# A change to a kernel

A Trainium2 kernel in raw Bass. Each change is traced through the code before it is run; then its result is given, and at the end why.

## The inputs

From the reference program:

~~~python
D_MODEL = 1024
BATCH = 1
SEQ = 1024
DEPTH = 2
D_CONV = 512
CONV_WIDTH = 31
N_HEADS = 8
D_HEAD_OUT = 64
D_ATTN = N_HEADS * D_HEAD_OUT
D_MIX = D_CONV + D_ATTN
Q_LORA = 256
KV_LORA = 128
N_IDX_HEADS = 8
D_IDX = 64
TOPK_MAX = 256
N_BUCKETS = 32
MAX_DISTANCE = 128
Q_BLOCK = 128
EPS = 1e-6
SPLIT_SIZES = (D_CONV, D_CONV, D_CONV, Q_LORA, KV_LORA, D_IDX, N_IDX_HEADS, D_ATTN)
D_IN_PROJ = sum(SPLIT_SIZES)
DEPTH_2 = 1
D_RG = D_MODEL
RG_BLOCK_W = 256
RG_BLOCKS = D_RG // RG_BLOCK_W
CONV_W = 4
RG_C = 8.0
HG_EXPAND = 128
HG_HEADS = D_MODEL // HG_EXPAND
HG_DK = HG_EXPAND
HG_DV = D_MODEL // HG_HEADS
HG_CHUNK = 32
F_MIN = 1e-30
D_FF = 4 * D_MODEL
NORM_EPS = 1e-6
SPLIT_SIZES_2 = (D_RG, D_RG, HG_HEADS * HG_DK, HG_HEADS * HG_DK, HG_HEADS * HG_DV, HG_HEADS * HG_DV, D_MODEL, D_MODEL)
D_IN = sum(SPLIT_SIZES_2)
SPLIT_POINTS = tuple(np.cumsum(SPLIT_SIZES_2)[:-1].tolist())
_drawn_inputs = setup_inputs
def setup_inputs(seed=0):
    out = dict(first_inputs(seed))
    for name, value in second_inputs(seed + 1).items():
        if name != "x":
            out[name + "_2"] = value
    return out
def setup_inputs(seed=0):
    import zlib
    import numpy as np
    out = dict(_drawn_inputs(seed))
    spreads = {}
    factors = {'conv_b': 2.841,
     'conv_ln_b': 3.891,
     'q_norm_g': 3.692,
     'norm_mix_2': 3.859,
     'b_r_2': 55.567,
     'b_i_2': 28.669,
     'hg_norm_2': 23.253,
     'norm_mlp_2': 12.406,
     'norm_final_2': 7.409,
     'conv_b_2': 5.228}
    for name, (base, spread) in spreads.items():
        noise = np.random.default_rng([zlib.crc32(name.encode()), seed]).standard_normal(out[name].shape)
        drawn = base * np.exp(spread * noise) if base else spread * noise
        out[name] = __import__('jax').numpy.asarray(drawn.astype(out[name].dtype))
    for name, factor in factors.items():
        out[name] = (out[name] * factor).astype(out[name].dtype)
    return out
~~~

## The kernel

This version passes the check below. Parts that the changes do not touch are left out, as marked.

~~~python
from contextlib import ExitStack
import concourse.bass as bass
import concourse.mybir as mybir
import numpy as np
F32, BF16, I32 = mybir.dt.float32, mybir.dt.bfloat16, mybir.dt.int32
ALU, ACT, AX = mybir.AluOpType, mybir.ActivationFunctionType, mybir.AxisListType
P = 128
T = 1024
NT = T // P
D = 1024
KT = D // P
LAYERS = 2
NH = 8
TAPS, TAPS_2 = 31, 4
TOPK = 256
EPS = 1e-6
NEG = -3.0e38
# ... lines 18 to 24 stand in the diff
CHUNKS += [(2, f"{c}{b}") for b in range(4) for c in B_CHUNKS]
CHUNKS += [(2, f"o{j}") for j in range(4)]
MLP = [("up", 0)] + [c for j in range(1, 16) for c in (("up", j), ("dn", j - 1))] + [("dn", 15)]
CHUNKS += [(2, f"{c}{j}") for c, j in MLP]
CHUNK_AT = {c: n for n, c in enumerate(CHUNKS)}
VEC = {}
_at = 0
for _name, _n in [("c", 8), ("g_pre", 16), ("conv_w", 2 * 4 * TAPS), ("conv_b", 8), ("ln_g", 8), ("ln_b", 8),
# ... lines 33 to 41 left out
    big = 16 + (np.log(nf / np.float32(16)) / np.float32(np.log(8.0)) * np.float32(16)).astype(np.int32)
# ... lines 43 to 58 left out
def build(nc, ap, events):
    ctx = ExitStack()
    with ctx:
# ... lines 62 to 71 left out
        s_conv_act = ctx.enter_context(nc.semaphore("conv_act"))
        s_conv_dve = ctx.enter_context(nc.semaphore("conv_dve"))
# ... lines 74 to 78 left out
        s_g_out = [ctx.enter_context(nc.semaphore(f"g_out{i}")) for i in range(4)]
        s_gemm = ctx.enter_context(nc.semaphore("gemm"))
        s_gp_in = ctx.enter_context(nc.semaphore("gp_in"))
# ... lines 82 to 100 left out
        s_qt_hi = ctx.enter_context(nc.semaphore("qt_hi"))
        s_qt_lo = ctx.enter_context(nc.semaphore("qt_lo"))
        s_r2 = ctx.enter_context(nc.semaphore("r2"))
        s_read_act = ctx.enter_context(nc.semaphore("read_act"))
# ... lines 105 to 108 left out
        s_rms = ctx.enter_context(nc.semaphore("rms"))
        s_rs_hi = ctx.enter_context(nc.semaphore("rs_hi"))
        s_rs_lo = ctx.enter_context(nc.semaphore("rs_lo"))
# ... lines 112 to 117 stand in the diff
        s_w_in = [ctx.enter_context(nc.semaphore(f"w_in{i}")) for i in range(RING)]
        s_w_split = ctx.enter_context(nc.semaphore("w_split"))
        s_weigh = ctx.enter_context(nc.semaphore("weigh"))
# ... lines 121 to 132 left out
        readers = (s_act_setup, s_conv_act, s_conv_dve, s_dve_setup, s_dve_step, s_gemm, s_hf, s_hgrn_act, s_hgrn_dve, s_latent_act, s_latent_dve, s_lmax, s_ot_lo, s_pt_lo, s_qt_lo, s_read_act, s_relu, s_weigh, s_x_sum, s_x_y, s_y_half, s_y_tok, s_ya)
# ... lines 134 to 136 left out
        def mark(sem, *what, by=1):
            counts[sem.name] = counts.get(sem.name, 0) + by
            assert (sem.name, *what) not in seen, (sem.name, what)
            seen[(sem.name, *what)] = counts[sem.name]
            return by
        def also(sem, *what):
            seen[(sem.name, *what)] = counts[sem.name]
        def when(sem, *what):
            return events[(sem.name, *what)] if events else 1
        con = sb("con", [P, NCON])
        ident, ones, reverse = con[:, 0:128], con[:, 128:256], con[:, 256:384]
# ... lines 148 to 174 left out
        big = [psum("big0", [P, 1024]), psum("big1", [P, 1024])]
# ... lines 176 to 181 left out
        def take(pe, pool, *what):
            n = turns.get(pool, 0) % len(pools[pool])
            turns[pool] = turns.get(pool, 0) + 1
            before = last_use.get((pool, n))
            if before and events:
                sem, value = events[("read", *before)]
                pe.wait_ge(sems[sem], value)
            last_use[(pool, n)] = what
            slot[what] = n
            return pools[pool][n]
        def freed(sem, *what):
            seen[("read", *what)] = (sem.name, counts[sem.name])
        def tile(pool, *what):
            return pools[pool][slot[what]]
# ... lines 196 to 203 left out
        def v_(name, i, n=1):
            return vec[:, VEC[name] + i:VEC[name] + i + n]
        hT = (ht_hi, ht_lo)
        AP_ = ap
        DIAG = [diag[:, 0, :], diag[:, 1, :]]
        TP = T + TAPS - 1
        X_TOK = fl(0, 8192).rearrange("p (t d) -> p t d", t=NT)
        A_CONV = fl(0, 4 * TP).rearrange("p (c t) -> p c t", c=4)
        ACC = fl(4 * TP, 4096).rearrange("p (c t) -> p c t", c=4)
# ... lines 213 to 233 left out
        RBC = fl(at, 1024)
# ... lines 235 to 249 left out
        HFW = fl(at - 256 - 1024, 1024)
        A_CONV_SQ = fl(0, 4096).rearrange("p (c t) -> p c t", c=4)
        LN_T = [bf(4 * TP, 4096).rearrange("p (c t) -> p c t", c=4), bf(4 * TP + 2048, 4096).rearrange("p (c t) -> p c t", c=4)]
        GB = [fl(at - 256 - 1024 - 1024 - 2048 - 4224 - 4096 + 1024 * i, 1024) for i in range(4)]
        cb = RBC.rearrange("p (k m) -> p k m", k=KT)
        GPR = HFW
        GLD = [HFW, RBC]
        def mask_of(tb):
            return causal[:, P:2 * P] if tb == 0 else causal[:, :] if tb == 1 else score[tb]
        def s_(at, n=1):
            return small[:, at:at + n]
        S_SSQ, S_RSTD, S_SSQ2, S_RSTD2, S_GS, S_W, S_NMX, S_SUM, S_RIN = 0, 8, 16, 24, 32, 96, 160, 162, 164
        S_CNT, S_KEEP, S_T, S_C, S_EPS = 168, 176, 184, 240, 248
# ... lines 263 to 286 left out
        FO = [fl(23552, 1024), fl(24576, 1024)]
        JNK = fl(25600, 1024)
        SP8, NSP8, LB, OLB = [SCOL[:, 8 * i:8 * i + 8] for i in range(4)]
# ... lines 290 to 297 stand in the diff
            sp.dma_start(AP_["xs"][l][i * P:(i + 1) * P, :], PB[i % 2]).then_inc(s_x_out[i % 2], mark(s_x_out[i % 2], l, i, by=16))
        @block.sync
        def _(sp):
            def ada(i):
                l, n, k = ADA_PIECES[i]
                if i >= 8:
                    sp.wait_ge(s_ada_used, when(s_ada_used, i - 8))
                sp.dma_start(ADA[:, i % 8, :], AP_["w_ada"][l, k * P:(k + 1) * P, n * 512:(n + 1) * 512]).then_inc(s_ada_in[i % 8], mark(s_ada_in[i % 8], i, by=16))
            def weights(n):
                if n >= RING:
                    sp.wait_ge(s_w_split, when(s_w_split, n - RING))
                sp.dma_start(stage[:, n % RING, :], AP_["w"][n]).then_inc(s_w_in[n % RING], mark(s_w_in[n % RING], n, by=16))
            sp.dma_start(vec[:, :], AP_["vec"]).then_inc(s_vec_in, mark(s_vec_in, by=16))
            for i in range(8):
                ada(i)
            sp.dma_start(hot[:, :], AP_["hot"]).then_inc(s_hot_in, mark(s_hot_in, by=16))
            sp.dma_start(relb[:, :], AP_["rel_bias"]).then_inc(s_relb_in, mark(s_relb_in, by=16))
            for i in range(NT):
                sp.dma_start(X_TOK[:, i, :], AP_["x"][i * P:(i + 1) * P, :]).then_inc(s_x_in[i], mark(s_x_in[i], 0, i, by=16))
                for j in range(3):
                    ada(8 + 3 * i + j)
                if i == 1:
                    sp.dma_start(con[:, :], AP_["con"]).then_inc(s_con_in, mark(s_con_in, by=16))
                if i == 2:
                    sp.wait_ge(s_act_setup, when(s_act_setup, "bias_row"))
                    sp.dma_start(AP_["rb"], bias_row).then_inc(s_rb_out, mark(s_rb_out, by=16))
                if i == 4:
                    sp.wait_ge(s_rb_out, when(s_rb_out))
                    sp.dma_start(TOEP, bass.AP(AP_["rb"].tensor, 0, [[1, P], [384, NH], [1, 2 * P]])).then_inc(s_toep_in, mark(s_toep_in, by=16))
            for n in range(RING):
                weights(n)
            for l in range(LAYERS):
                sp.dma_start(gate_row[:, l, :], AP_["b_gate"][l:l + 1, :].partition_broadcast(P)).then_inc(s_b_gate_in, mark(s_b_gate_in, l, by=16))
# ... lines 331 to 341 stand in the diff
                    sp.wait_ge(s_dve_setup, when(s_dve_setup, "gate_row", 0))
                    sp.dma_start(GPR, AP_["g_post"][1:2, :].partition_broadcast(P)).then_inc(s_gp_in, mark(s_gp_in, 1, by=16))
                for l in range(LAYERS):
                    if n == (l + 1) * len(L_CHUNKS) + 2:
                        for i in range(NT):
# ... lines 347 to 349 left out
                            else:
                                sp.wait_ge(s_weigh, when(s_weigh, "uv", l, NT - 1, NH - 1))
                                sp.wait_ge(s_turn, when(s_turn, "all", l, NT - 1, NH - 1))
                            src = AP_["x"] if l == 0 else AP_["xs"][l - 1]
                            sp.dma_start(PB[i % 2], src[i * P:(i + 1) * P, :]).then_inc(s_x_old[i % 2], mark(s_x_old[i % 2], l, i, by=16))
# ... lines 355 to 357 left out
                if n == CHUNK_AT[(2, "o2")]:
                    sp.wait_ge(s_hgrn_dve, when(s_hgrn_dve, "y2_f", 3, 1))
                    sp.wait_ge(s_hgrn, when(s_hgrn, "o_ss", 3, 1))
                    for i in range(NT):
                        sp.wait_ge(s_x_out[i % 2], when(s_x_out[i % 2], 1, i))
                        sp.dma_start(XR[:, i, :], AP_["xs"][1][i * P:(i + 1) * P, :]).then_inc(s_x_in[i], mark(s_x_in[i], 2, i, by=16))
# ... lines 364 to 366 left out
            sp.dma_start(NF, AP_["norm_final"].partition_broadcast(P)).then_inc(s_nf_in, mark(s_nf_in, by=16))
            for i in range(NT):
                sp.wait_ge(s_fin, when(s_fin, i))
                sp.dma_start(AP_["out"][i * P:(i + 1) * P, :], FO[i % 2]).then_inc(s_out[i % 2], mark(s_out[i % 2], i, by=16))
# ... lines 371 to 373 left out
        def _(pool):
# ... lines 375 to 377 left out
            for n in range(len(CHUNKS)):
# ... lines 379 to 384 left out
                pool.tensor_tensor(w_lo[:, n % RING, :], stage[:, n % RING, :], w_hi[:, n % RING, :], ALU.subtract).then_inc(s_w_split, mark(s_w_split, n))
        @block.tensor
        def _(pe):
# ... lines 388 to 399 left out
            def ada_cols(l):
                g = take(pe, "big", "ada", l)
                for n in range(4):
                    for k in range(KT):
                        i = ADA_AT[(l, n, k)]
                        pe.wait_ge(s_ada_in[i % 8], when(s_ada_in[i % 8], i))
                        for q in range(4):
                            ins = pe.matmul(g[:, (n * 4 + q) * 8 + k:(n * 4 + q) * 8 + k + 1],
                                            ADA[:, i % 8, q * P:(q + 1) * P], s_(S_C + k),
                                            start=True, stop=True)
                        ins.then_inc(s_ada_used, mark(s_ada_used, i))
                also(s_ada_used, "all", "ada", l)
# ... lines 412 to 433 left out
            def gates(l, c):
                pe.wait_ge(s_w_split, when(s_w_split, CHUNK_AT[(l, f"g{c}")]))
                gemm_f(l, f"g{c}", 0, ("g", l, 2 * c))
                gemm_f(l, f"g{c}", 1, ("g", l, 2 * c + 1))
                chunk_used(l, f"g{c}", s_gemm)
# ... lines 439 to 451 left out
            def ones_sum(key, srcs):
                g = take(pe, "big", *key)
                for half in range(2):
                    for j, s in enumerate(srcs):
                        ins = pe.matmul(g[:, half * 512:(half + 1) * 512], ones, s[:, half * 512:(half + 1) * 512],
                                        start=j == 0, stop=j == len(srcs) - 1)
                ins.then_inc(s_gemm, mark(s_gemm, *key))
            def out_proj(l, yT):
                for c in range(4):
                    pe.wait_ge(s_w_split, when(s_w_split, CHUNK_AT[(l, f"o{c}")]))
# ... lines 462 to 474 left out
            pe.matmul(g[0:NH, 0:384], relb[:, :], hot[:, :], start=True, stop=True).then_inc(s_turn, mark(s_turn, "bias"))
            pe.wait_ge(s_act_setup, when(s_act_setup, "c_act"))
            ada_cols(0)
            pe.wait_ge(s_con_in, when(s_con_in))
            for l in range(LAYERS):
                transpose_x(l)
                pe.wait_ge(s_ht_lo, when(s_ht_lo, "all", l))
                for ct in range(4):
                    pe.wait_ge(s_w_split, when(s_w_split, CHUNK_AT[(l, f"u{ct}")]))
                    gemm_f(l, f"u{ct}", 0, ("uv", l, ct))
                    gemm_f(l, f"u{ct}", 1, ("ug", l, ct))
                    chunk_used(l, f"u{ct}", s_gemm)
                pe.wait_ge(s_w_split, when(s_w_split, CHUNK_AT[(l, "cq")]))
                gemm_f(l, "cq", 0, ("cq", l, 0))
                gemm_f(l, "cq", 1, ("cq", l, 1))
                chunk_used(l, "cq", s_gemm)
                pe.wait_ge(s_w_split, when(s_w_split, CHUNK_AT[(l, "kvk")]))
                gemm_f(l, "kvk", 0, ("kv", l))
                gemm_f(l, "kvk", 1, ("ki", l))
                chunk_used(l, "kvk", s_gemm)
                pe.wait_ge(s_latent_act, when(s_latent_act, "cq_sq", l))
                ones_sum(("cqs", l), [SQ[:, 0:1024], SQ[:, 1024:2048]])
# ... lines 497 to 503 stand in the diff
                for tb in range(NT):
                    for k in range(KT):
# ... lines 506 to 512 stand in the diff
                    ins = pe.transpose(g[:, s * P:(s + 1) * P], RAW[:, s * P:(s + 1) * P], ident)
                ins.then_inc(s_gemm, mark(s_gemm, "kvtok", l))
                pe.wait_ge(s_latent_dve, when(s_latent_dve, "cq_lo", l, 1))
                for n in range(4):
                    g = take(pe, "big", "qi", l, n)
                    for half in range(2):
                        for k in range(2):
                            ins = mm3(pe, g[:, half * 512:(half + 1) * 512],
                                      [x[:, 0, k * 512 + n * P:k * 512 + (n + 1) * P] for x in w],
# ... lines 522 to 531 stand in the diff
                    N = (tb + 1) * P
                    for h in range(NH):
                        g = take(pe, "big", "s", l, tb, h)
                        r0 = (h % 2) * 64
                        for c0 in range(0, N, 512):
                            c1 = min(N, c0 + 512)
# ... lines 538 to 543 stand in the diff
                for n in range(4):
                    gemm_f(l, "pw2", n, ("pw2", l, n), rhs=LN_T, kts=4, cw=512)
                chunk_used(l, "pw2", s_gemm)
# ... lines 547 to 553 stand in the diff
                pe.wait_ge(s_w_split, when(s_w_split, CHUNK_AT[(l, "uq")]))
                pe.wait_ge(s_w_split, when(s_w_split, CHUNK_AT[(l, "uv")]))
                uq, uv = chunk(l, "uq", 2), chunk(l, "uv", 1)
                pe.wait_ge(s_latent_dve, when(s_latent_dve, "kvtok_lo", l))
                steps = [(tb, h) for tb in range(NT) for h in range(NH)]
                def queries(tb):
                    g = take(pe, "big", "qt", l, tb)
                    for h in range(NH):
                        for k in range(2):
                            ins = mm3(pe, g[:, h * P:(h + 1) * P], [x[:, k, h * P:(h + 1) * P] for x in uq],
                                      [x[:, k, tb * P:(tb + 1) * P] for x in CQ], k == 0, k == 1)
                    ins.then_inc(s_gemm, mark(s_gemm, "qt", l, tb))
                def logits(tb, h):
                    N = (tb + 1) * P
                    pe.wait_ge(s_qt_lo, when(s_qt_lo, l, tb))
                    g = take(pe, "big", "lg", l, tb, h)
# ... lines 570 to 731 left out
        def _(act):
# ... lines 733 to 749 left out
            for l in range(LAYERS):
# ... lines 751 to 760 left out
                for ct in range(4):
                    act.wait_ge(s_gemm, when(s_gemm, "uv", l, ct))
                    act.activation(A_CONV[:, ct, TAPS - 1:TP], tile("big", "uv", l, ct)[:, :], ACT.Copy).then_inc(s_read_act, mark(s_read_act, "uv", l, ct))
                    freed(s_read_act, "uv", l, ct)
                    act.wait_ge(s_gemm, when(s_gemm, "ug", l, ct))
                    act.activation(ACC[:, ct, :], tile("big", "ug", l, ct)[:, :], ACT.Sigmoid).then_inc(s_read_act, mark(s_read_act, "ug", l, ct))
# ... lines 767 to 769 left out
                for k in range(2):
                    act.wait_ge(s_gemm, when(s_gemm, "cq", l, k))
                    g = tile("big", "cq", l, k)
                    act.activation(CQ_RAW[:, k, :], g[:, :], ACT.Copy).then_inc(s_latent_act, mark(s_latent_act, "cq_raw", l, k))
                    act.activation(SQ[:, k * T:(k + 1) * T], g[:, :], ACT.Square).then_inc(s_latent_act, mark(s_latent_act, "cq_sq", l, k))
# ... lines 775 to 778 left out
                act.activation(RAW, tile("big", "kv", l)[:, :], ACT.Copy).then_inc(s_latent_act, mark(s_latent_act, "kv_raw", l))
                act.activation(HFW, tile("big", "kv", l)[:, :], ACT.Square).then_inc(s_latent_act, mark(s_latent_act, "kv_sq", l))
                freed(s_latent_act, "kv", l)
                act.wait_ge(s_gemm, when(s_gemm, "ki", l))
                act.activation(RB, tile("big", "ki", l)[:, :], ACT.Copy).then_inc(s_latent_act, mark(s_latent_act, "ki_raw", l))
                act.activation(KID[0], tile("big", "ki", l)[:, :], ACT.Copy).then_inc(s_latent_act, mark(s_latent_act, "ki_hi", l))
# ... lines 785 to 787 left out
                act.activation(RB, tile("big", "cqs", l)[:, :], ACT.Sqrt, scale=1.0 / 256, bias=s_(S_EPS)).then_inc(s_latent_act, mark(s_latent_act, "cq_rms", l))
                freed(s_latent_act, "cqs", l)
                act.wait_ge(s_gemm, when(s_gemm, "kvs", l))
                act.activation(SQ[:, 0:T], tile("big", "kvs", l)[:, :], ACT.Sqrt, scale=1.0 / 128, bias=s_(S_EPS)).then_inc(s_latent_act, mark(s_latent_act, "kv_rms", l))
                freed(s_latent_act, "kvs", l)
                if l == 0:
                    act.wait_ge(s_ada_used, when(s_ada_used, 31))
                else:
                    act.wait_ge(s_weigh, when(s_weigh, "uv", l - 1, NT - 1, NH - 1))
                    act.wait_ge(s_xn, when(s_xn, l, NT - 1))
                def gate(ct, buf):
                    act.wait_ge(s_gemm, when(s_gemm, "g", l, ct))
                    act.activation(buf, tile("big", "g", l, ct)[:, :], ACT.Silu).then_inc(s_read_act, mark(s_read_act, "g", l, ct))
                    freed(s_read_act, "g", l, ct)
                    act.wait_ge(s_read_act, when(s_read_act, "g", l, ct))
                    act.dma_start(AP_["gs"][ct], buf).then_inc(s_g_out[ct % 4], mark(s_g_out[ct % 4], l, ct, by=16))
                gate(0, GB[0])
                gate(1, GB[1])
                for k in range(2):
                    act.wait_ge(s_latent_dve, when(s_latent_dve, "cq_n", l, k))
# ... lines 808 to 839 stand in the diff
                    N = (tb + 1) * P
                    act.wait_ge(s_gemm, when(s_gemm, "s", l, tb, h))
                    if i >= 2:
# ... lines 843 to 854 stand in the diff
                    act.activation(ht_hi[:, n, :], GLD[n % 2], ACT.Copy).then_inc(s_conv_act, mark(s_conv_act, "yc_hi", l, n))
                    if n < 2:
                        act.wait_ge(s_conv_dve, when(s_conv_dve, "yc_lo", l, n))
                        act.dma_start(GLD[n % 2], AP_["gs"][n + 2]).then_inc(s_g_in[n % 2], mark(s_g_in[n % 2], l, n + 2, by=16))
                for c in range(2):
                    for tp in range(4):
                        act.wait_ge(s_gemm, when(s_gemm, "yc", l, c, tp))
                        act.activation(X_TOK[:, 2 * tp:2 * tp + 2, c * 512:(c + 1) * 512], tile("big", "yc", l, c, tp)[:, :].rearrange("p (j c) -> p j c", j=2),
                                       ACT.Copy).then_inc(s_y_half, mark(s_y_half, l, c, tp))
                        freed(s_y_half, "yc", l, c, tp)
                steps = [(tb, h) for tb in range(NT) for h in range(NH)]
                n = len(steps)
                act.wait_ge(s_conv_dve, when(s_conv_dve, "yc_lo", l, 3))
                def queries(tb):
# ... lines 869 to 871 left out
                    act.activation(QT[tb % 2][0], tile("big", "qt", l, tb)[:, :].rearrange("p (h t) -> p h t", h=NH), ACT.Copy,
                                   scale=float(P) ** (-0.5)).then_inc(s_qt_hi, mark(s_qt_hi, l, tb))
                queries(0)
                for i in range(n + 7):
                    if i < n and steps[i][1] == 0:
# ... lines 877 to 879 left out
                        else:
                            for ct in range(4):
                                act.wait_ge(s_g_out[ct], when(s_g_out[ct], l, ct + 4))
                        act.dma_start(GR[tb % 2], AP_["gs"][4:8, :, tb * P:(tb + 1) * P].rearrange("c p t -> p c t")).then_inc(s_gr_in[tb % 2], mark(s_gr_in[tb % 2], l, tb, by=16))
                    if 2 <= i < n + 2:
                        tb, h = steps[i - 2]
                        for q0 in range(0, tb + 1, 4):
# ... lines 887 to 890 left out
                            act.activation(PT[h % 2][0][:, q0 * P:(q0 + m) * P], tile("t", "pt", l, tb, h, q0)[:, 0:m * P], ACT.Copy).then_inc(s_pt_hi, mark(s_pt_hi, l, tb, h, q0))
                    if 4 <= i < n + 4:
                        tb, h = steps[i - 4]
                        act.wait_ge(s_weigh, when(s_weigh, "ov", l, tb, h))
                        if i >= 6:
                            act.wait_ge(s_weigh, when(s_weigh, "uv", l, *steps[i - 6]))
                        act.activation(OT[h % 2][0], tile("o", "o", l, i - 1)[:, 0:P], ACT.Copy).then_inc(s_ot_hi, mark(s_ot_hi, l, tb, h))
# ... lines 898 to 922 left out
                act.activation(out, tile("big", *key)[:, :], func, **kw).then_inc(s_read_act, mark(s_read_act, *key))
# ... lines 924 to 942 left out
                    g = tile("big", "f", b, c)
# ... lines 944 to 956 left out
                    act.activation(VT[:, 2 * tp:2 * tp + 2, :], tile("big", "v", b, tp)[:, :].rearrange("p (j c) -> p j c", j=2)[:, :, 0:256], ACT.Copy).then_inc(s_hgrn_act, mark(s_hgrn_act, "v_in", b, tp))
# ... lines 958 to 1047 left out
        def _(dve):
            steps_ = [0]
            def step(ins):
                steps_[0] += 1
                ins.then_inc(s_dve_step, 1)
                dve.wait_ge(s_dve_step, steps_[0])
# ... lines 1054 to 1058 left out
            def ada(l):
                dve.wait_ge(s_ada_used, when(s_ada_used, "all", "ada", l))
                step(dve.tensor_reduce(s_(S_T, 16), tile("big", "ada", l)[:, 0:128].rearrange("p (n k) -> p n k", k=8), AX.X, ALU.add))
                freed_by_step("ada", l)
                step(dve.tensor_tensor(GSL[l], s_(S_T, 16), v_("b_ada", l * 24, 16), ALU.add))
                dve.scalar_tensor_tensor(GSL[l][:, 8:16], GSL[l][:, 8:16], 1.0, v_("g_pre", l * 8, 8), ALU.add, ALU.mult).then_inc(s_dve_setup, mark(s_dve_setup, "gain", l))
            def freed_by_step(*what):
                seen[("read", *what)] = ("dve_step", steps_[0])
            def gate(l):
                dve.wait_ge(s_ada_used, when(s_ada_used, "all", "gate", l))
                dve.wait_ge(s_b_gate_in, when(s_b_gate_in, l))
                dve.wait_ge(s_gp_in, when(s_gp_in, l))
                step(dve.tensor_tensor(gate_row[:, l, :], gate_row[:, l, :], tile("big", "gate", l)[:, :], ALU.add))
                freed_by_step("gate", l)
                dve.tensor_tensor(gate_row[:, l, :], gate_row[:, l, :], GPR, ALU.mult).then_inc(s_dve_setup, mark(s_dve_setup, "gate_row", l))
# ... lines 1074 to 1079 left out
            def ht_part(l):
                for half in range(2):
                    for kp in range(4):
                        dve.wait_ge(s_gemm, when(s_gemm, "hx", l, half, kp))
                        g = tile("big", "hx", l, half, kp)
                        for kk in range(2):
# ... lines 1086 to 1088 left out
                            dve.tensor_scalar(HF[kk], g[:, kk * 512:(kk + 1) * 512], GSL[l][:, 8 + k:9 + k], GSL[l][:, k:k + 1], ALU.mult, ALU.add).then_inc(s_hf, mark(s_hf, l, half, k))
                        freed(s_hf, "hx", l, half, kp)
                        for kk in range(2):
                            k = 2 * kp + kk
                            dve.wait_ge(s_ht_hi, when(s_ht_hi, l, half, k))
                            dve.tensor_tensor(ht_lo[:, k, half * 512:(half + 1) * 512], HF[kk], ht_hi[:, k, half * 512:(half + 1) * 512], ALU.subtract).then_inc(s_ht_lo, mark(s_ht_lo, l, half, k))
# ... lines 1095 to 1098 left out
            for i in range(NT):
                dve.tensor_scalar(X_TOK[:, i, :], X_TOK[:, i, :], s_(S_RSTD2 + i), None, ALU.mult).then_inc(s_xn, mark(s_xn, 0, i))
            ada(0)
            for l in range(LAYERS):
                dve.wait_ge(s_dve_setup, when(s_dve_setup, "gain", l))
                ht_part(l)
                if l == 0:
                    dve.wait_ge(s_act_setup, when(s_act_setup, "toep_hi"))
                    dve.tensor_tensor(toep_lo[:, :, :], TOEP, toep_hi[:, :, :], ALU.subtract).then_inc(s_dve_setup, mark(s_dve_setup, "toep_lo"))
                dve.memset(A_CONV[:, :, 0:TAPS - 1], 0.0).then_inc(s_dve_setup, mark(s_dve_setup, "pad", l))
                dve.wait_ge(s_dve_setup, when(s_dve_setup, "pad", l))
                def latents():
                    dve.wait_ge(s_latent_act, when(s_latent_act, "ki_hi", l))
                    dve.tensor_tensor(KID[1], RB, KID[0], ALU.subtract).then_inc(s_latent_dve, mark(s_latent_dve, "ki_lo", l))
                    dve.wait_ge(s_latent_act, when(s_latent_act, "cq_rms", l))
                    step(dve.reciprocal(RB, RB))
                    for k in range(2):
                        dve.wait_ge(s_latent_act, when(s_latent_act, "cq_raw", l, k))
                        dve.scalar_tensor_tensor(CQ_RAW[:, k, :], CQ_RAW[:, k, :], v_("qg", l * 2 + k), RB, ALU.mult, ALU.mult).then_inc(s_latent_dve, mark(s_latent_dve, "cq_n", l, k))
                    dve.wait_ge(s_latent_act, when(s_latent_act, "kv_rms", l))
                    step(dve.reciprocal(SQ[:, 0:T], SQ[:, 0:T]))
                    dve.scalar_tensor_tensor(RAW, RAW, v_("kvg", l), SQ[:, 0:T], ALU.mult, ALU.mult).then_inc(s_latent_dve, mark(s_latent_dve, "kv_n", l))
                    for k in range(2):
                        dve.wait_ge(s_latent_act, when(s_latent_act, "cq_hi", l, k))
# ... lines 1123 to 1131 stand in the diff
                    step(dve.tensor_scalar(ACC[:, ct, :], A_CONV[:, ct, 0:T], v_("conv_w", w0), v_("conv_b", l * 4 + ct), ALU.mult, ALU.add))
                    for k in range(1, TAPS):
                        ins = dve.scalar_tensor_tensor(ACC[:, ct, :], A_CONV[:, ct, k:k + T], v_("conv_w", w0 + k), ACC[:, ct, :], ALU.mult, ALU.add)
# ... lines 1135 to 1140 stand in the diff
                dve.wait_ge(s_latent_act, when(s_latent_act, "kvtok_hi", l))
                dve.tensor_tensor(KVK[1], tile("big", "kvtok", l)[:, :].rearrange("p (s c) -> p s c", s=NT), KVK[0], ALU.subtract).then_inc(s_latent_dve, mark(s_latent_dve, "kvtok_lo", l))
# ... lines 1143 to 1165 stand in the diff
                for i, (tb, h) in enumerate(steps):
                    N = (tb + 1) * P
                    w = s_(S_W + tb * 8 + h)
                    dve.wait_ge(s_relu, when(s_relu, l, i))
                    if h == 0:
# ... lines 1171 to 1175 left out
                        step(dve.tensor_tensor(score[tb][:, N - P:N], score[tb][:, N - P:N], causal[:, P:2 * P], ALU.add))
                    else:
                        dve.wait_ge(s_acc, when(s_acc, l, i - 1))
                        dve.scalar_tensor_tensor(score[tb], PB[i % 2][:, 0:N], w, score[tb], ALU.mult, ALU.add).then_inc(s_acc, mark(s_acc, l, i))
# ... lines 1180 to 1182 left out
                cnt = s_(S_CNT, nb)
                def count(thr, op=ALU.is_ge):
                    for j, tb in enumerate(TBS):
# ... lines 1186 to 1191 stand in the diff
                        dve.wait_ge(s_g_in[n % 2], when(s_g_in[n % 2], l, n))
                        dve.wait_ge(s_turn, when(s_turn, "wi", l))
                        dve.tensor_tensor(GLD[n % 2], tile("big", "pw2", l, n)[:, :], GLD[n % 2], ALU.mult).then_inc(s_conv_dve, mark(s_conv_dve, "yc", l, n))
                        freed(s_conv_dve, "pw2", l, n)
                        dve.wait_ge(s_conv_act, when(s_conv_act, "yc_hi", l, n))
                        dve.tensor_tensor(ht_lo[:, n, :], GLD[n % 2], ht_hi[:, n, :], ALU.subtract).then_inc(s_conv_dve, mark(s_conv_dve, "yc_lo", l, n))
                    dve.wait_ge(s_conv_dve, when(s_conv_dve, "yc_lo", l, 3))
                    if l == 0:
                        dve.tensor_copy(cb, s_(S_C, 8).unsqueeze(2).broadcast_to((P, 8, P))).then_inc(s_dve_setup, mark(s_dve_setup, "cb"))
                count(lambda j: 0.0)
                step(dve.tensor_scalar(hit, cnt, TOPK - 0.5, None, ALU.is_ge))
                step(dve.tensor_scalar(u, hit, 31, None, ALU.logical_shift_left))
# ... lines 1204 to 1216 stand in the diff
                    count(lambda j: fbits[:, j:j + 1].bitcast(F32))
                    step(dve.tensor_scalar(hit, cnt, TOPK - 0.5, None, ALU.is_ge))
                    step(dve.copy_predicated(u, hit, cand))
                step(dve.tensor_tensor(fbits, u, flip, ALU.bitwise_xor))
                count(lambda j: fbits[:, j:j + 1].bitcast(F32), ALU.is_gt)
                step(dve.tensor_scalar(s_(S_KEEP, nb), cnt, -1.0, TOPK + 0.5, ALU.mult, ALU.add))
                for j, tb in enumerate(TBS):
# ... lines 1224 to 1227 left out
                    step(dve.tensor_tensor_scan(run, eq, eq, 0.0, ALU.add, ALU.max))
                    step(dve.scalar_tensor_tensor(eq, run, s_(S_KEEP + j), eq, ALU.is_le, ALU.mult))
                    step(dve.scalar_tensor_tensor(eq, score[tb], thr, eq, ALU.is_gt, ALU.add))
                    step(dve.tensor_scalar(score[tb], eq, -1.0, -NEG, ALU.add, ALU.mult))
                steps = [(tb, h) for tb in range(NT) for h in range(NH)]
                n = len(steps)
                def queries(tb):
                    dve.wait_ge(s_qt_hi, when(s_qt_hi, l, tb))
                    dve.scalar_tensor_tensor(QT[tb % 2][1], tile("big", "qt", l, tb)[:, :].rearrange("p (h t) -> p h t", h=NH), float(P) ** (-0.5),
                                             QT[tb % 2][0], ALU.mult, ALU.subtract).then_inc(s_qt_lo, mark(s_qt_lo, l, tb))
                    freed(s_qt_lo, "qt", l, tb)
                queries(0)
                for i in range(n + 8):
                    if 1 <= i <= n:
# ... lines 1242 to 1244 left out
                        dve.tensor_scalar(DIAG[h % 2], ident, s_(S_RIN + h % 2), None, ALU.mult).then_inc(s_diag, mark(s_diag, l, tb, h))
                    if i < n:
# ... lines 1247 to 1251 left out
                        dve.tensor_tensor_reduce(PB[h % 2][:, 0:N], tile("big", "lg", l, tb, h)[:, 0:N], mask_of(tb), 1.0, NEG, ALU.add, ALU.max,
                                                 s_(S_NMX + h % 2)).then_inc(s_lmax, mark(s_lmax, l, tb, h))
                        freed(s_lmax, "lg", l, tb, h)
                        dve.wait_ge(s_lmax, when(s_lmax, l, tb, h))
                        dve.tensor_scalar(s_(S_NMX + h % 2), s_(S_NMX + h % 2), -1.0, None, ALU.mult).then_inc(s_nmx, mark(s_nmx, l, tb, h))
# ... lines 1257 to 1296 left out
                        dve.tensor_tensor(y, y, tile("big", "ya", l, c, tp)[:, :].rearrange("p (j c) -> p j c", j=2), ALU.add).then_inc(s_y_tok, mark(s_y_tok, l, c, tp))
# ... lines 1298 to 1458 left out
                    dve.tensor_tensor(x, x, tile("big", "y", 2, c, tp)[:, :].rearrange("p (j c) -> p j c", j=2)[:, :, 0:256], ALU.add).then_inc(s_x_y, mark(s_x_y, c, tp))
# ... lines 1460 to 1479 left out
                        dve.tensor_tensor(XR[:, t, :], XR[:, t, :], tile("big", "dn", j, t)[:, :], ALU.add).then_inc(s_x_sum, mark(s_x_sum, j, t))
# ... lines 1481 to 1502 left out
        for ct in range(4):
# ... lines 1504 to 1559 left out
~~~

## The check

Each version is built for the chip and then run in the instruction-level simulator with its race detector on. The run must end, and the outputs must be finite and agree with the reference within bounds. A version can fail by a data race, a semaphore race, a deadlock, NaN or inf, wrong values, a read of memory that it has not written, or a refusal by the build. The simulator fills memory that was never written with NaN and refuses most reads of bytes that still belong to an earlier tile.

## Change 1, to the kernel above

~~~diff
--- before.py
+++ after.py
@@ -18,7 +18,7 @@
 CH = 2048
 RING = 3
 DC = 512
-L_CHUNKS = ["u0", "u1", "u2", "u3", "cq", "kvk", "g0", "g1", "qi", "g2", "g3", "pw2", "oc0", "oc1",
+L_CHUNKS = ["u0", "u1", "u2", "u3", "cq", "kvk", "g0", "qi", "g1", "g2", "g3", "pw2", "oc0", "oc1",
             "uq", "uv", "oa0", "oa1"]
 B_CHUNKS = ["xa", "f", "q", "v", "ri", "ga", "ma", "gg", "mb"]
 CHUNKS = [(l, c) for l in range(LAYERS) for c in L_CHUNKS]
@@ -112,6 +112,7 @@
         s_sq = ctx.enter_context(nc.semaphore("sq"))
         s_rb_out = ctx.enter_context(nc.semaphore("rb_out"))
         s_toep_in = ctx.enter_context(nc.semaphore("toep_in"))
+        s_tap = ctx.enter_context(nc.semaphore("tap"))
         s_turn = ctx.enter_context(nc.semaphore("turn"))
         s_vec_in = ctx.enter_context(nc.semaphore("vec_in"))
         s_w_hi_split = ctx.enter_context(nc.semaphore("w_hi_split"))
@@ -290,8 +291,8 @@
         units = [("r", 0), ("i", 0), ("r", 1), ("i", 1)] + [(c, n) for c in ("ga", "ma", "gg", "mb") for n in range(2)]
         FINISH = (10, 11)
         hsteps = [(c, st) for c in range(2) for st in ["diag"] + list(range(7)) + ["tr", "ds", "o", "ss"]]
-        ADA_PIECES = [(0, n, k) for n in range(4) for k in range(KT)] + [(0, n, k) for n in (4, 5) for k in range(KT)]
-        ADA_PIECES += [(1, n, k) for n in range(6) for k in range(KT)]
+        ADA_PIECES = [(l, n, k) for l in range(LAYERS) for n in range(4) for k in range(KT)]
+        ADA_PIECES += [(l, n, k) for l in range(LAYERS) for n in (4, 5) for k in range(KT)]
         ADA_AT = {p: i for i, p in enumerate(ADA_PIECES)}
         def x_out(sp, l, i):
             sp.wait_ge(s_xnew, when(s_xnew, l, i))
@@ -331,11 +332,11 @@
             for n in range(RING, len(CHUNKS)):
                 weights(n)
                 if n == CHUNK_AT[(0, "uq")]:
-                    for ct in range(4):
+                    for ct in range(2):
                         sp.wait_ge(s_g_out[ct], when(s_g_out[ct], 0, ct))
                     sp.wait_ge(s_gemm, when(s_gemm, "s", 0, NT - 1, NH - 1))
                     for i in range(32, 96):
-                        if i == 40:
+                        if i == 64:
                             sp.wait_ge(s_conv_dve, when(s_conv_dve, "yc_lo", 0, 3))
                             sp.dma_start(GPR, AP_["g_post"][0:1, :].partition_broadcast(P)).then_inc(s_gp_in, mark(s_gp_in, 0, by=16))
                         ada(i)
@@ -497,7 +498,6 @@
                 pe.wait_ge(s_latent_act, when(s_latent_act, "kv_sq", l))
                 ones_sum(("kvs", l), [HFW])
                 gates(l, 0)
-                gates(l, 1)
                 pe.wait_ge(s_w_split, when(s_w_split, CHUNK_AT[(l, "qi")]))
                 w = chunk(l, "qi", 1)
                 g = take(pe, "t", "wi", l)
@@ -506,7 +506,6 @@
                         ins = mm3(pe, g[:, tb * 8:tb * 8 + 8], [x[:, k, tb * P:(tb + 1) * P] for x in hT],
                                   [x[:, 0, 1024 + k * 8:1024 + k * 8 + 8] for x in w], k == 0, k == KT - 1)
                 ins.then_inc(s_turn, mark(s_turn, "wi", l))
-                gates(l, 2)
                 pe.wait_ge(s_latent_dve, when(s_latent_dve, "kv_n", l))
                 g = take(pe, "big", "kvtok", l)
                 for s in range(NT):
@@ -522,10 +521,6 @@
                                       [x[:, k, half * 512:(half + 1) * 512] for x in CQ], k == 0, k == 1)
                     ins.then_inc(s_gemm, mark(s_gemm, "qi", l, n))
                 chunk_used(l, "qi", s_gemm)
-                pe.wait_ge(s_conv_dve, when(s_conv_dve, "conv", l, 3))
-                ones_sum(("mean", l), [ACC[:, c, :] for c in range(4)])
-                pe.wait_ge(s_conv_act, when(s_conv_act, "ln_sq", l))
-                ones_sum(("var", l), [A_CONV_SQ[:, c, :] for c in range(4)])
                 pe.wait_ge(s_latent_dve, when(s_latent_dve, "ki_lo", l))
                 pe.wait_ge(s_latent_dve, when(s_latent_dve, "qi_lo", l, 3))
                 for tb in range(2, NT):
@@ -538,6 +533,23 @@
                             ins = mm3(pe, g[:, c0:c1], [x[r0:r0 + 64, h // 2, tb * P:(tb + 1) * P] for x in QI],
                                       [x[r0:r0 + 64, c0:c1] for x in KID], True, True)
                         ins.then_inc(s_gemm, mark(s_gemm, "s", l, tb, h))
+                pe.wait_ge(s_conv_dve, when(s_conv_dve, "gated", l))
+                g = take(pe, "big", "conv", l)
+                for k in range(TAPS):
+                    pe.wait_ge(s_tap, when(s_tap, l, k))
+                    for half in range(2):
+                        ins = pe.matmul(g[:, half * 512:(half + 1) * 512], DIAG[k % 2], A_CONV[:, 3, half * 512 + k:half * 512 + k + 512],
+                                        start=k == 0, stop=k == TAPS - 1)
+                    ins.then_inc(s_gemm, mark(s_gemm, "tap", l, k))
+                pe.wait_ge(s_conv_dve, when(s_conv_dve, "conv", l, 2))
+                pe.wait_ge(s_conv_act, when(s_conv_act, "conv", l, 3))
+                ones_sum(("mean", l), [ACC[:, c, :] for c in range(4)])
+                pe.wait_ge(s_conv_act, when(s_conv_act, "ln_sq", l))
+                ones_sum(("var", l), [A_CONV_SQ[:, c, :] for c in range(4)])
+                if l == 0:
+                    ada_cols(1)
+                gates(l, 1)
+                gates(l, 2)
                 gates(l, 3)
                 pe.wait_ge(s_w_split, when(s_w_split, CHUNK_AT[(l, "pw2")]))
                 pe.wait_ge(s_conv_dve, when(s_conv_dve, "ln_lo", l, 3))
@@ -547,7 +559,6 @@
                 if l == 0:
                     pe.wait_ge(s_dve_setup, when(s_dve_setup, "cb"))
                     ada_gate(0)
-                    ada_cols(1)
                     ada_gate(1)
                 pe.wait_ge(s_conv_dve, when(s_conv_dve, "yc_lo", l, 3))
                 out_half(l, "c", [x[:, 0:4, :] for x in hT])
@@ -808,32 +819,13 @@
                     act.activation(CQ[0][:, k, :], CQ_RAW[:, k, :], ACT.Copy).then_inc(s_latent_act, mark(s_latent_act, "cq_hi", l, k))
                 act.wait_ge(s_latent_dve, when(s_latent_dve, "kv_n", l))
                 act.activation(KVT[0], RAW, ACT.Copy).then_inc(s_latent_act, mark(s_latent_act, "kvt_hi", l))
-                gate(2, GB[2])
-                gate(3, GB[3])
-                for ct in (4, 5):
-                    act.wait_ge(s_g_out[ct - 4], when(s_g_out[ct - 4], l, ct - 4))
-                    gate(ct, GLD[ct % 2])
                 act.wait_ge(s_gemm, when(s_gemm, "kvtok", l))
                 act.activation(KVK[0], tile("big", "kvtok", l)[:, :].rearrange("p (s c) -> p s c", s=NT), ACT.Copy).then_inc(s_latent_act, mark(s_latent_act, "kvtok_hi", l))
                 for n in range(4):
                     act.wait_ge(s_gemm, when(s_gemm, "qi", l, n))
-                    for j in range(4):
+                    for j in range(2):
                         act.wait_ge(s_g_out[j], when(s_g_out[j], l, j))
                     act.activation(QI[0][:, n, :], tile("big", "qi", l, n)[:, :], ACT.Copy).then_inc(s_latent_act, mark(s_latent_act, "qi_hi", l, n))
-                for c in range(4):
-                    act.wait_ge(s_conv_dve, when(s_conv_dve, "ln_c", l, c))
-                    act.activation(A_CONV_SQ[:, c, :], ACC[:, c, :], ACT.Square).then_inc(s_conv_act, mark(s_conv_act, "ln_sq", l, c))
-                also(s_conv_act, "ln_sq", l)
-                act.wait_ge(s_gemm, when(s_gemm, "var", l))
-                act.wait_ge(s_g_out[1], when(s_g_out[1], l, 5))
-                act.activation(RBC, tile("big", "var", l)[:, :], ACT.Sqrt, scale=1.0 / DC, bias=s_(S_EPS)).then_inc(s_conv_act, mark(s_conv_act, "ln_rms", l))
-                freed(s_conv_act, "var", l)
-                for c in range(4):
-                    act.wait_ge(s_conv_dve, when(s_conv_dve, "ln_z", l, c))
-                    act.activation(A_CONV_SQ[:, c, :], ACC[:, c, :], ACT.Silu, scale=v_("ln_g", l * 4 + c), bias=v_("ln_b", l * 4 + c)).then_inc(s_conv_act, mark(s_conv_act, "ln_y", l, c))
-                act.wait_ge(s_conv_act, when(s_conv_act, "ln_y", l, 3))
-                for c in range(4):
-                    act.activation(LN_T[0][:, c, :], A_CONV_SQ[:, c, :], ACT.Copy).then_inc(s_conv_act, mark(s_conv_act, "ln_hi", l, c))
                 act.wait_ge(s_latent_dve, when(s_latent_dve, "cq_lo", l, 1))
                 steps = [(tb, h) for tb in TBS for h in range(NH)]
                 for i, (tb, h) in enumerate(steps):
@@ -843,12 +835,36 @@
                         act.wait_ge(s_acc, when(s_acc, l, i - 2))
                     act.activation(PB[i % 2][:, 0:N], tile("big", "s", l, tb, h)[:, 0:N], ACT.Relu).then_inc(s_relu, mark(s_relu, l, i))
                     freed(s_relu, "s", l, tb, h)
-                act.wait_ge(s_conv_dve, when(s_conv_dve, "ln_z", l, 3))
-                for ct in (6, 7):
-                    act.wait_ge(s_g_out[ct - 6], when(s_g_out[ct - 6], l, ct - 2))
-                    gate(ct, GLD[ct % 2])
+                for k in range(TAPS):
+                    if k >= 2:
+                        act.wait_ge(s_gemm, when(s_gemm, "tap", l, k - 2))
+                    act.activation(DIAG[k % 2], ident, ACT.Copy, scale=v_("conv_w", (l * 4 + 3) * TAPS + k)).then_inc(s_tap, mark(s_tap, l, k))
+                act.wait_ge(s_gemm, when(s_gemm, "tap", l, TAPS - 1))
+                act.activation(ACC[:, 3, :], tile("big", "conv", l)[:, :], ACT.Identity, bias=v_("conv_b", l * 4 + 3)).then_inc(s_conv_act, mark(s_conv_act, "conv", l, 3))
+                freed(s_conv_act, "conv", l)
+                for c in range(4):
+                    act.wait_ge(s_conv_dve, when(s_conv_dve, "ln_c", l, c))
+                    act.activation(A_CONV_SQ[:, c, :], ACC[:, c, :], ACT.Square).then_inc(s_conv_act, mark(s_conv_act, "ln_sq", l, c))
+                also(s_conv_act, "ln_sq", l)
+                act.wait_ge(s_gemm, when(s_gemm, "var", l))
+                act.activation(RBC, tile("big", "var", l)[:, :], ACT.Sqrt, scale=1.0 / DC, bias=s_(S_EPS)).then_inc(s_conv_act, mark(s_conv_act, "ln_rms", l))
+                freed(s_conv_act, "var", l)
+                act.wait_ge(s_gemm, when(s_gemm, "kvs", l))
+                gate(2, HFW)
+                act.wait_ge(s_g_out[2], when(s_g_out[2], l, 2))
+                gate(3, HFW)
+                for c in range(4):
+                    act.wait_ge(s_conv_dve, when(s_conv_dve, "ln_z", l, c))
+                    act.activation(A_CONV_SQ[:, c, :], ACC[:, c, :], ACT.Silu, scale=v_("ln_g", l * 4 + c), bias=v_("ln_b", l * 4 + c)).then_inc(s_conv_act, mark(s_conv_act, "ln_y", l, c))
+                act.wait_ge(s_conv_act, when(s_conv_act, "ln_y", l, 3))
+                for c in range(4):
+                    act.activation(LN_T[0][:, c, :], A_CONV_SQ[:, c, :], ACT.Copy).then_inc(s_conv_act, mark(s_conv_act, "ln_hi", l, c))
+                for ct in range(4, 8):
+                    act.wait_ge(s_g_out[(ct - 1) % 4], when(s_g_out[(ct - 1) % 4], l, ct - 1))
+                    gate(ct, HFW)
                 for n in range(2):
-                    act.wait_ge(s_g_out[n + 2], when(s_g_out[n + 2], l, n + 6))
+                    act.wait_ge(s_g_out[3], when(s_g_out[3], l, 7))
+                    act.wait_ge(s_conv_dve, when(s_conv_dve, "ln_z", l, 3))
                     act.dma_start(GLD[n], AP_["gs"][n]).then_inc(s_g_in[n], mark(s_g_in[n], l, n, by=16))
                 for n in range(4):
                     act.wait_ge(s_conv_dve, when(s_conv_dve, "yc", l, n))
@@ -1123,9 +1139,7 @@
                         dve.tensor_tensor(CQ[1][:, k, :], CQ_RAW[:, k, :], CQ[0][:, k, :], ALU.subtract).then_inc(s_latent_dve, mark(s_latent_dve, "cq_lo", l, k))
                     dve.wait_ge(s_latent_act, when(s_latent_act, "kvt_hi", l))
                     dve.tensor_tensor(KVT[1], RAW, KVT[0], ALU.subtract).then_inc(s_latent_dve, mark(s_latent_dve, "kvt_lo", l))
-                for ct in range(4):
-                    if ct == 3:
-                        latents()
+                for ct in range(3):
                     dve.wait_ge(s_read_act, when(s_read_act, "ug", l, ct))
                     step(dve.tensor_tensor(A_CONV[:, ct, TAPS - 1:TP], A_CONV[:, ct, TAPS - 1:TP], ACC[:, ct, :], ALU.mult))
                     w0 = (l * 4 + ct) * TAPS
@@ -1135,6 +1149,9 @@
                         if k < TAPS - 1:
                             step(ins)
                     ins.then_inc(s_conv_dve, mark(s_conv_dve, "conv", l, ct))
+                dve.wait_ge(s_read_act, when(s_read_act, "ug", l, 3))
+                dve.tensor_tensor(A_CONV[:, 3, TAPS - 1:TP], A_CONV[:, 3, TAPS - 1:TP], ACC[:, 3, :], ALU.mult).then_inc(s_conv_dve, mark(s_conv_dve, "gated", l))
+                latents()
                 dve.wait_ge(s_turn, when(s_turn, "wi", l))
                 dve.tensor_scalar(s_(S_W, 64), tile("t", "wi", l)[:, 0:64], float(NH ** (-0.5) * 64 ** (-0.5)), None, ALU.mult).then_inc(s_latent_dve, mark(s_latent_dve, "w_idx", l))
                 freed(s_latent_dve, "wi", l)
@@ -1143,23 +1160,10 @@
                 freed(s_latent_dve, "kvtok", l)
                 for n in range(4):
                     dve.wait_ge(s_latent_act, when(s_latent_act, "qi_hi", l, n))
-                    for j in range(4):
+                    for j in range(2):
                         dve.wait_ge(s_g_out[j], when(s_g_out[j], l, j))
                     dve.tensor_tensor(QI[1][:, n, :], tile("big", "qi", l, n)[:, :], QI[0][:, n, :], ALU.subtract).then_inc(s_latent_dve, mark(s_latent_dve, "qi_lo", l, n))
                     freed(s_latent_dve, "qi", l, n)
-                dve.wait_ge(s_gemm, when(s_gemm, "mean", l))
-                for c in range(4):
-                    dve.scalar_tensor_tensor(ACC[:, c, :], tile("big", "mean", l)[:, :], -1.0 / DC, ACC[:, c, :], ALU.mult, ALU.add).then_inc(s_conv_dve, mark(s_conv_dve, "ln_c", l, c))
-                freed(s_conv_dve, "mean", l)
-                dve.wait_ge(s_conv_act, when(s_conv_act, "ln_rms", l))
-                step(dve.reciprocal(RBC, RBC))
-                for c in range(4):
-                    dve.wait_ge(s_conv_act, when(s_conv_act, "ln_sq", l, c))
-                    dve.wait_ge(s_conv_dve, when(s_conv_dve, "ln_c", l, c))
-                    dve.tensor_tensor(ACC[:, c, :], ACC[:, c, :], RBC, ALU.mult).then_inc(s_conv_dve, mark(s_conv_dve, "ln_z", l, c))
-                for c in range(4):
-                    dve.wait_ge(s_conv_act, when(s_conv_act, "ln_hi", l, c))
-                    dve.tensor_tensor(LN_T[1][:, c, :], A_CONV_SQ[:, c, :], LN_T[0][:, c, :], ALU.subtract).then_inc(s_conv_dve, mark(s_conv_dve, "ln_lo", l, c))
                 steps = [(tb, h) for tb in TBS for h in range(NH)]
                 dve.wait_ge(s_latent_dve, when(s_latent_dve, "w_idx", l))
                 dve.wait_ge(s_causal_set, when(s_causal_set))
@@ -1186,6 +1190,22 @@
                         N = (tb + 1) * P
                         ins = dve.tensor_scalar(is_over[tb], score[tb], thr(j), 0.0, op, ALU.add, accum_out=cnt[:, j:j + 1])
                     step(ins)
+                def less_mean():
+                    dve.wait_ge(s_gemm, when(s_gemm, "mean", l))
+                    for c in range(4):
+                        dve.scalar_tensor_tensor(ACC[:, c, :], tile("big", "mean", l)[:, :], -1.0 / DC, ACC[:, c, :], ALU.mult, ALU.add).then_inc(s_conv_dve, mark(s_conv_dve, "ln_c", l, c))
+                    freed(s_conv_dve, "mean", l)
+                def scale_to_unit():
+                    dve.wait_ge(s_conv_act, when(s_conv_act, "ln_rms", l))
+                    step(dve.reciprocal(RBC, RBC))
+                    for c in range(4):
+                        dve.wait_ge(s_conv_act, when(s_conv_act, "ln_sq", l, c))
+                        dve.wait_ge(s_conv_dve, when(s_conv_dve, "ln_c", l, c))
+                        dve.tensor_tensor(ACC[:, c, :], ACC[:, c, :], RBC, ALU.mult).then_inc(s_conv_dve, mark(s_conv_dve, "ln_z", l, c))
+                def split_normed():
+                    for c in range(4):
+                        dve.wait_ge(s_conv_act, when(s_conv_act, "ln_hi", l, c))
+                        dve.tensor_tensor(LN_T[1][:, c, :], A_CONV_SQ[:, c, :], LN_T[0][:, c, :], ALU.subtract).then_inc(s_conv_dve, mark(s_conv_dve, "ln_lo", l, c))
                 def gated_convolution():
                     for n in range(4):
                         dve.wait_ge(s_gemm, when(s_gemm, "pw2", l, n))
@@ -1204,13 +1224,19 @@
                 step(dve.tensor_scalar(flip, u, 31, None, ALU.arith_shift_right))
                 step(dve.tensor_scalar(flip, flip, 0x7fffffff, -1, ALU.bitwise_and, ALU.bitwise_xor))
                 for bit in range(30, -1, -1):
-                    if bit == 25:
+                    if bit == 22:
+                        less_mean()
+                    if bit == 19:
+                        scale_to_unit()
+                    if bit == 15:
+                        split_normed()
+                    if bit == 10:
                         gated_convolution()
-                    if l == 0 and bit == 19:
+                    if l == 0 and bit == 6:
                         gate(0)
-                    if l == 0 and bit == 14:
+                    if l == 0 and bit == 17:
                         ada(1)
-                    if l == 0 and bit == 9:
+                    if l == 0 and bit == 3:
                         gate(1)
                     step(dve.tensor_scalar(cand, u, 1 << bit, None, ALU.bitwise_or))
                     step(dve.tensor_tensor(fbits, cand, flip, ALU.bitwise_xor))
~~~

### Trace

1. The hunks in order.
- L_CHUNKS: "qi" moves ahead of "g1". Ring indices 7 and 8 swap.
- A semaphore `s_tap` is added.
- ADA_PIECES becomes: all n 0..3 of layers 0 and 1, then all n 4,5.
- SP: two g_out waits instead of four before the second batch of ada pieces; the GPR load moves from i==40 to i==64.
- PE: `gates(l, 1)`, `gates(l, 2)`, mean and var leave their early places. After the scores come a 31-tap PE convolution of channel tile 3 (DIAG, A_CONV, one "big" slot), mean, var, `ada_cols(1)` for l==0, then gates 1, 2, 3. The later `ada_cols(1)` goes.
- ACT: gates 2..7 go through HFW; QI waits for two stores; tap diagonals, the bias add and layer norm come after the relus.
- DVE: convolves three tiles, makes "gated", and runs layer norm pieces inside the bit search at 22, 19 and 15. gated_convolution is at 10, gate(0) at 6, ada(1) at 17, gate(1) at 3.

2. Chunk numbers for layer 0 are u0..u3 = 0..3, cq 4, kvk 5, g0 6, qi 7, g1 8, g2 9, g3 10, pw2 11, oc0 12, oc1 13, uq 14. PE consumes u0..u3, cq, kvk, g0, qi, g1, g2, g3, pw2, which matches the list. Consumption order and ring order agree.

3. Ada pieces. Index 0..31 is (0, n 0..3), 32..63 is (1, n 0..3), 64..79 is (0, 4/5), 80..95 is (1, 4/5). PE consumes ada_cols(0), ada_cols(1), ada_gate(0), ada_gate(1), the same order. Each piece from 8 on waits `when(s_ada_used, i - 8)`, which suits eight slots. GPR is loaded at i==64, whose preceding wait is yc_lo of layer 0. Does that wait need pieces 64 on? yc_lo needs pw2 and the gates, not ada_gate, so this place adds no cycle by itself.

4. When do pieces 32..63 get issued? SP issues 0..7, then `ada(8 + 3 * i + j)` for i 0..7, ending at 8+21+2 = 31. The rest come only from `for i in range(32, 96)` under `if n == CHUNK_AT[(0, "uq")]`, so after `weights(14)`.

5. `weights(14)` runs `sp.wait_ge(s_w_split, when(s_w_split, n - RING))`, with n - RING = 11, the split of pw2. Pool increments s_w_split once per chunk in order, at the subtract into `w_lo[:, n % RING, :]`. For chunk 11 that is slot 11 % 3 = 2, whose earlier holder is chunk 8, g1. Pool's waits stand in left-out lines, but w_lo slot 2 cannot be rewritten before PE has read g1 from it without racing; the `chunk_used(l, f"g{c}", s_gemm)` call in gates marks that release.

6. Where does PE read g1 (chunk 8)? In `gates(l, 1)`, which now stands after
`if l == 0: ada_cols(1)`.
ada_cols(1) first runs `pe.wait_ge(s_ada_in[i % 8], when(s_ada_in[i % 8], i))` with i = 32. The PE queue keeps program order, so g1 is not used until pieces 32..63 have arrived.

7. The ring by hand at that moment. PE has finished chunks 0..7. Split 8 needs 5 released: done. Split 9 needs 6 (g0): done. Split 10 needs 7 (qi): done. Split 11 needs 8 (g1): not done. SP: weights(11) needs split 8, weights(12) needs split 9, weights(13) needs split 10, all passing; weights(14) needs split 11 and stops. The ada loop behind it never starts.
- PE waits for piece 32, from SP.
- SP waits for split 11, from Pool.
- Pool waits for PE's use of g1, behind the wait for piece 32.

8. Might piece 32 come from elsewhere? The SP block prints ada calls only in the opening eight, the three per x tile, and this loop. Lines 347–349, 355–357 and 364–366 are left out, but each sits in SP's same stream inside or after the ring loop, at conditions for other chunks, and a second load of one piece would trip the `mark` assertion `(sem.name, *what) not in seen`. In the earlier version ada_cols(1) came after pw2 and ada_gate(0), when g1..g3 and pw2 were released, so split 11 did not depend on it. The cycle stands.

9. Other engines then stop too. DVE reaches bit 17 and `ada(1)` waits for "all","ada",1. ACT finishes "ln_rms" and may do no more than stall at gate(2), since g 2 is never computed. None of them feeds SP.

10. Does something fail before this point? The tap loop: ACT writes DIAG[0], DIAG[1], then for k = 2 waits "tap" 0 before rewriting DIAG[0]; k = 30 waits tap 28. PE waits `s_tap` k each time, and the "tap" increment sits on the second half, after the first half in order. Scale by a [128,1] column and Identity with a pointer bias fit ACTIVATE.

11. PE's convolution reads A_CONV[:, 3, half*512+k : +512]; the maximum is 512+30+512 = 1054 = TP, in bounds. Its pad is zeroed by the DVE memset, and "gated" is waited for. Each output half is 512 fp32 columns, one 2 KiB bank, with start at k == 0. ACC[:, 3, :] held the sigmoid; ACT overwrites it after the last tap, which follows PE's wait on "gated", DVE's last read of it.

12. HFW before gate(2): kv_sq was read by PE for "kvs", and the ACT line `act.wait_ge(s_gemm, when(s_gemm, "kvs", l))` closes it. Gate 3 waits for store 2. QI's reduced waits match GB[0] and GB[1] being the only early gate buffers left. "mean" waits for conv tiles 2 and 3. less_mean at bit 22 comes after PE can run "mean", and var's slot is freed by ACT's bias read; no stop arises there before ada_cols(1).

13. Do later scores overlap A_CONV or ACC, which now live longer? The placement of score and PB is in left-out lines. X_TOK (0..8192) is written by the "yc" copies while score is kept as the attention mask, so overlap there is unlikely; nothing printed shows one.

14. Forecast. The certain fault is the cycle of steps 4 to 7: PE's ada_cols(1) before gates(0, 1), SP's ada loop behind weights(14), and Pool's split of chunk 11 behind chunk 8. It holds on every schedule and no printed line shows an earlier race. The run is expected to hang in layer 0.

Verdict before the run: it deadlocks (chance of passing: 4 in 100).

### Result

The version deadlocked.

~~~text
DeadlockException: Deadlock detected!
simulate(): machine quiescent with 55 timeline(s) still parked — deadlock:
  core 0 I-152: parked on SemWait { wait: SyncWait { sync_type: semaphore, id: 171, ant_name: Some("w_split"), wait_mode: sem_ge_imm, wait_value: Some(12), wait_reg: None }, receive_overhead_ns: 0 }
  core 0 I-21008: parked on SemWait { wait: SyncWait { sync_type: semaphore, id: 127, ant_name: Some("gemm"), wait_mode: sem_ge_imm, wait_value: Some(111), wait_reg: None }, receive_overhead_ns: 8 }
  core 0 I-24600: parked on SemWait { wait: SyncWait { sync_type: semaphore, id: 110, ant_name: Some("ada_used"), wait_mode: sem_ge_imm, wait_value: Some(64), wait_reg: None }, receive_overhead_ns: 7 }
[cut]
~~~

## Trying a fix

Steps 4 to 7 found it. `w_split` 12 is SP's wait in `weights(14)` for chunk 11; `ada_used` 64 is DVE's `ada(1)`; `gemm` 111 is ACT's wait for g 2, recounted. The repair must let PE release g1 before `ada_cols(1)`.

~~~diff
--- before.py
+++ after.py
@@ -547,9 +547,9 @@
                 pe.wait_ge(s_conv_act, when(s_conv_act, "ln_sq", l))
                 ones_sum(("var", l), [A_CONV_SQ[:, c, :] for c in range(4)])
-                if l == 0:
-                    ada_cols(1)
                 gates(l, 1)
                 gates(l, 2)
                 gates(l, 3)
+                if l == 0:
+                    ada_cols(1)
                 pe.wait_ge(s_w_split, when(s_w_split, CHUNK_AT[(l, "pw2")]))
                 pe.wait_ge(s_conv_dve, when(s_conv_dve, "ln_lo", l, 3))
~~~

With g1, g2 and g3 consumed first, split 11 and `weights(14)` pass, and SP reaches piece 32. The six gates need only ACT, which needs nothing from DVE past bit 19, so `ada(1)` at bit 17 adds no cycle. `ada_cols(1)` stays ahead of pw2, and the slot of "ada" is freed before the second pw2 tile. The remaining risk is a race that the hang hid, in left-out placements or in the HFW reuse. Chance of passing: 82 in 100.

The patched version passed the check.

The patched version passes in the simulator (it was not run on a chip), which confirms the cycle. The patch cures it, giving up `ada_cols(1)` ahead of gates 1 to 3. "must" is too strong: SP could issue pieces 32 to 63 before `weights(14)`. "need only ACT" is false: the gates also wait for Pool's splits 8 to 10, and, as `big` has two slots, the first of them takes the slot of "mean", which DVE frees at bit 22. The count to `gemm` 111 includes transpose marks that are left out.

## Why change 1 failed

The rule, from the code: each engine's instructions stand in program order, so a wait blocks everything behind it, the release of a ring slot included. Before the change, PE had used g1 to g3 and pw2 by the time it waited for a piece from behind `weights(14)`. A chip would hang too: the Trainium skill, on the page "Debugging Trainium Hangs", lists an unsatisfiable set of semaphore waits as a usual cause.

The trace in hindsight. The forecast was right, and steps 4 to 7 decided it. Step 5 inferred Pool's release wait, which is left out, and step 8 argued past SP's left-out lines; the hang and the passing run agree with both. Step 6 is wrong that `ada_cols(1)` first waits for piece 32: its `take` comes before that and waits for DVE to free the slot of "mean", which DVE does at bit 22, so the cycle is unchanged. Step 13 guessed about score placement from left-out lines; the patched version passes with that layout, which settles it for the simulator only.

To carry over. When a consumer of one DMA stream moves earlier on an engine, check that the issuing queue reaches those loads without first passing any wait that depends, directly or through other engines, on something this same engine does only after the moved code.
